# A change to a kernel

A Trainium2 kernel in Tile for eight cores. Each change is traced through the code before it is run; then its result is given, and at the end why.

## The inputs

From the reference program:

~~~python
D_MODEL = 2048
BATCH = 1
SEQ = 512
DEPTH = 1
CHUNK = 64
Q_BLOCK = 128
SB_HEAD_DIM = 64
SB_WIDTH = D_MODEL // 2
SB_HEADS = SB_WIDTH // SB_HEAD_DIM
CONV_GROUP_DIM = 64
CONV_WIDTH = D_MODEL // 4
CONV_GROUPS = CONV_WIDTH // CONV_GROUP_DIM
CONV_KERNEL = 31
SG_HEAD_DIM = 128
SG_WIDTH = D_MODEL // 4
SG_HEADS = SG_WIDTH // SG_HEAD_DIM
SG_CHUNK = 128
D_MIX = SB_WIDTH + CONV_WIDTH + SG_WIDTH
D_IN_PROJ = 3 * SB_WIDTH + 2 * CONV_WIDTH + 2 * SG_WIDTH
D_FF = ((8 * D_MODEL // 3 + 255) // 256) * 256
FFN_CONV_KERNEL = 3
EPS = 1e-6
kernel_name = 'hybrid_sb_conformer_sgmlp_block'
_first_inputs = setup_float32
_narrow_inputs = setup_float32
~~~

The reference program's inputs, by name, type and shape, before any split over the cores:

~~~text
x: bfloat16 [1, 512, 2048]
mix_norm: bfloat16 [1, 2048]
w_in: bfloat16 [1, 2048, 5120]
conv_w: bfloat16 [1, 31, 512]
conv_b: bfloat16 [1, 512]
conv_ln_g: bfloat16 [1, 512]
conv_ln_b: bfloat16 [1, 512]
sg_v_norm: bfloat16 [1, 512]
sg_w: bfloat16 [1, 4, 128, 128]
sg_b: bfloat16 [1, 4, 128]
merge_norm: bfloat16 [1, 2048]
w_out: bfloat16 [1, 2048, 2048]
ffn_norm: bfloat16 [1, 2048]
w_gate: bfloat16 [1, 2048, 5632]
w_up: bfloat16 [1, 2048, 5632]
ffn_conv_w: bfloat16 [1, 3, 5632]
ffn_conv_b: bfloat16 [1, 5632]
w_down: bfloat16 [1, 5632, 2048]
final_norm: bfloat16 [2048]
~~~

## The kernel

This version passes the check below. Parts that the changes do not touch are left out, as marked.

~~~python
from concourse import mybir
import concourse.bass as bass
from contextlib import ExitStack
BF = mybir.dt.bfloat16
F32 = mybir.dt.float32
F32R = mybir.dt.float32r
ACT = mybir.ActivationFunctionType
ALU = mybir.AluOpType
AX = mybir.AxisListType
ET = mybir.EngineType
EPS = 1e-6
KT = 16
CH = 256
PAD = 16
def input_shard_spec():
    a = ("core_a", "core_b", "hbm")
    return {
        "x": (None, a, None),
        "w_gate": (None, None, a),
        "w_up": (None, None, a),
        "w_down": (None, a, None),
        "w_out": (None, None, a),
# ... lines 23 to 30 left out
class Merge:
    LAT = 0.17
    def __init__(self, banks=8):
        self.free = {}
        self.events = {}
        self.chains = []
        self.banks = banks
    def add(self, prio, gen):
        self.chains.append([prio, len(self.chains), gen, 0.0, None, None, None])
# ... lines 40 to 57 left out
    def run(self):
        live = [c for c in self.chains if self._advance(c)]
        while live:
            cand = []
            for c in list(live):
# ... lines 63 to 72 left out
                if step[0] == "X":
                    ts = [max(c[3] + self.LAT, self.free.get(e, 0.0)) for e in "AD"]
                    k = 0 if ts[0] + step[1] <= ts[1] + step[2] else 1
                    cand.append((ts[k], c[0], c[1], c, "AD"[k], step[1 + k]))
                    continue
                if len(step) > 2 and step[2] > self.banks - (c[0] >= 10) * (step[2] > 0):
                    continue
                same = c[5] == "P" and step[0] == "P"
                t = max(c[3] if same else c[3] + self.LAT, self.free.get(step[0], 0.0))
                cand.append((t, c[0], c[1], c, step[0], step[1]))
            if not live:
                break
            assert cand, [(c[0], c[4]) for c in live]
            best = min(cand, key=lambda e: e[:3])
            limit = best[0] + best[5] * (1.0 if best[1] >= 10 and best[4] != "P" else 0.6)
            best = min((e for e in cand if e[4] == best[4] and e[0] <= limit), key=lambda e: (e[1], e[0], e[2]))
            t, c, eng, dur = best[0], best[3], best[4], best[5]
            step = c[4]
# ... lines 91 to 93 left out
            if step[0] == "X":
                c[6] = eng
            elif len(step) > 2:
                self.banks -= step[2]
            if not self._advance(c):
                live.remove(c)
def kernel(tc, ins, outs):
    nc = tc.nc
    out = outs[0]
    V, S, T, G, SY = nc.vector, nc.scalar, nc.tensor, nc.gpsimd, nc.sync
    groups = [list(range(8))]
    S.preload_act_table_set("natural_log_exp_and_others")
    pid = nc.partition_id()
    head = pid // 2
    par = pid % 2
    with tc.sbuf_pool(name="cst", bufs=1) as cp, tc.sbuf_pool(name="wts", bufs=1) as wp, \
            tc.sbuf_pool(name="act", bufs=1) as ap, tc.sbuf_pool(name="tmp", bufs=2) as tp, \
            tc.psum_pool(name="ps", bufs=8) as pp, ExitStack() as late:
        stg = ExitStack()
        sa = stg.enter_context(tc.sbuf_pool(name="sa", bufs=1))
        late.enter_context(tc.manual_schedule(engines={ET.PE, ET.Activation, ET.DVE, ET.Pool, ET.SP}))
        def ps(name, dt=F32, n=512):
            return pp.tile([128, n], dt, name=name, tag="ps")
        x_in, w_in = ins["x"], ins["w_in"]
        xown = sa.tile([128, 1024], BF, name="xown")
        xt = sa.tile([64, 8, 256], BF, name="xt")
        stg0 = sa.tile([16, 128], BF, name="stg0")
        stg1 = sa.tile([36, 64], BF, name="stg1")
        stg2 = sa.tile([4, 128], BF, name="stg2")
        stg3 = sa.tile([24, 128], BF, name="stg3")
        gv = cp.tile([128, 128], BF, name="gv")
        sgb = cp.tile([128, 128], BF, name="sgb")
        sgw = sa.tile([128, 128], BF, name="sgw")
        fg8 = sa.tile([8, 256], BF, name="fg8")
        r_cw, r_cb, r_lg, r_lb, r_mc, NR = 1, 0, 32, 33, 34, 35
        r_fn, r_ms, r_mg = 0, 2, 3
        G.memset(stg3[:], 0.0)
        def ld(out_, in_):
            return SY.dma_start(out=out_, in_=in_)
        def new_w(name):
            return sa.tile([128, KT, 128], BF, name=name)
        def ld_w(w, o, c, n):
            return ld(w[:, :, o:o + n], w_in[0, :, bass.ds(c, n)].rearrange("(k p) c -> p k c", p=128))
        w_cv, w_q, w_k, w_u, w_v, w_vv = (new_w(f"w{i}") for i in range(6))
        fcw, fcb = ins["ffn_conv_w"], ins["ffn_conv_b"]
# ... lines 139 to 146 left out
        ld(stg1[r_mc:r_mc + 1, :], ins["merge_norm"][0:1, bass.ds(pid * 64 + 1024, 64)])
        ld(stg2[r_fn:r_fn + 2, :], ins["ffn_norm"][0].rearrange("(k p) -> k p", p=128))
        ld(sgw[:], ins["sg_w"][0, bass.ds(head, 1), :, :].rearrange("o i j -> (o i) j"))
        ld(stg2[r_ms:r_ms + 1, :], ins["merge_norm"][0:1, bass.ds(pid * 128, 128)])
        ld(stg2[r_mg:r_mg + 1, :], ins["merge_norm"][0:1, bass.ds(head * 128 + 1536, 128)])
        def ld_q(h):
            return ld(w_q[:, 8 * h:8 * h + 8, :], w_in[0, 1024 * h:1024 * h + 1024, bass.ds(pid * 128, 128)].rearrange("(k p) c -> p k c", p=128))
        ld_q(0)
        recent = []
        def bulk(out_, in_):
            d = SY.dma_start(out=out_, in_=in_)
            if len(recent) >= 2:
                tc.add_manual_dep(d.ins, recent[-2].ins.name,
                                  mybir.DependencyInfo(mybir.DependencyClass.Sync, mybir.DependencyReason.DATA),
                                  reason="bound the bulk loads in flight")
            recent.append(d)
            return d
        xo = ap.tile([64, 8, 256], BF, name="xo")
        wo_a = wp.tile([128, 8, 256], BF, name="wo_a")
        wo_b = wp.tile([128, 4, 256], BF, name="wo_b")
        wo_c = wp.tile([128, 4, 256], BF, name="wo_c")
        wo = ins["w_out"]
        wg = [wp.tile([128, KT, n], BF, name=f"wg{i}") for i, n in enumerate((384, 320))]
        wu = [wp.tile([128, KT, n], BF, name=f"wu{i}") for i, n in enumerate((384, 320))]
        def loads():
            yield ("ev", "gate")
            d = ld_q(1)
            tc.add_manual_dep(d.ins, hsent[-1].ins.name,
                              mybir.DependencyInfo(mybir.DependencyClass.Sync, mybir.DependencyReason.DATA),
                              reason="the exchange of h goes first")
            ld_w(w_k, 0, pid * 128 + 1024, 128)
            ld_w(w_u, 0, head * 128 + 4096, 128)
            ld(gv[:], ins["sg_v_norm"][0:1, bass.ds(head * 128, 128)].to_broadcast([128, 128]))
            ld(sgb[:], ins["sg_b"][0, bass.ds(head, 1), :].to_broadcast([128, 128]))
            ld_w(w_v, 0, head * 128 + 4608, 128)
            ld_w(w_vv, 0, pid * 128 + 2048, 128)
            ld(xt[:], x_in[0].rearrange("t (s c) -> t s c", s=8))
            yield ("set", "xo0")
            for k in range(3):
                ld(stg3[5 * k:5 * k + 5, :], fcw[0, k, 0:640].rearrange("(j p) -> j p", p=128))
            ld(stg3[15:18, 0:64], fcw[0, :, 640:704])
            ld(stg3[18:23, :], fcb[0, 0:640].rearrange("(j p) -> j p", p=128))
            ld(stg3[23:24, 0:64], fcb[0:1, 640:704])
            ld(fg8[:], ins["final_norm"].rearrange("(b c) -> b c", c=256))
            bulk(wo_b[:], wo[0, 1024:1536, :].rearrange("(p f) c -> p f c", f=4))
            bulk(wo_c[:], wo[0, 1536:2048, :].rearrange("(k p) c -> p k c", p=128))
            bulk(wo_a[:], wo[0, 0:1024, :].rearrange("(k p) c -> p k c", p=128))
            for i, (c0, n) in enumerate(((0, 384), (384, 320))):
                for w, nm in ((wg, "w_gate"), (wu, "w_up")):
                    for q in range(4):
                        bulk(w[i][:, 4 * q:4 * q + 4, :],
                             ins[nm][0, 512 * q:512 * q + 512, c0:c0 + n].rearrange("(k p) c -> p k c", p=128))
            yield ("set", "loads")
        ident = cp.tile([128, 128], BF, name="ident")
        G.memset(ident[:], 1.0)
        G.affine_select(out=ident[:], in_=ident[:], pattern=[[-1, 128]], compare_op=ALU.is_equal, fill=0.0, base=0, channel_multiplier=1)
        identf = cp.tile([128, 128], F32, name="identf")
        m2c = sa.tile([128, 128], F32, name="m2c")
# ... lines 205 to 207 left out
        epsc = cp.tile([128, 1], F32, name="epsc")
        G.memset(epsc[:], EPS)
        zeroc = cp.tile([128, 1], F32, name="zeroc")
        G.memset(zeroc[:], 0.0)
        m16 = cp.tile([128, 8, 16], F32, name="m16")
        sel = cp.tile([128, 8 * 144], BF, name="sel")
        gT = cp.tile([128, 16], F32, name="gT")
        cc_ = cp.tile([128, 28], F32, name="cc_")
        rsx = cp.tile([128, 2], F32, name="rsx")
        rs2b = [ap.tile([128, CH], F32, name=f"rs2b{c}") for c in range(2)]
        hs = [sa.tile([128, 512], BF, name=f"hs{c}") for c in range(2)]
        hsent = []
        dC0 = ap.tile([128, 8, 516], BF, name="dC0")
        cv_ = cp.tile([128, 36], F32, name="cv_")
        coef = cp.tile([128, 32], F32, name="coef")
        toep = sa.tile([128, 32, 64], BF, name="toep")
        bcen = cp.tile([128, 1], F32, name="bcen")
        sgwT = cp.tile([128, 128], BF, name="sgwT")
        fg = cp.tile([128, 256], F32, name="fg")
        fg2 = cp.tile([128, 256], F32, name="fg2")
        hTs = [ap.tile([128, 8, 512], BF, name=f"hT{c}") for c in range(2)]
        hT = [h[:].rearrange("p r (k t) -> p r k t", k=8) for h in hTs]
        qT = [ap.tile([128, CH], BF, name=f"qT{c}") for c in range(2)]
        kT = [ap.tile([128, CH], BF, name=f"kT{c}") for c in range(2)]
        vv = [ap.tile([128, 2, 128], BF, name=f"vv{c}") for c in range(2)]
        ht = ap.tile([128, PAD + 256], BF, name="ht")
        G.memset(ht[:, 0:PAD], 0.0)
        pS = [ap.tile([128, CH], BF, name=f"pS{c}") for c in range(2)]
        pG = [ap.tile([128, 128], BF, name=f"pG{c}") for c in range(2)]
        pB = [ap.tile([64, CH], BF, name=f"pB{c}") for c in range(2)]
        dS = [ap.tile([128, 8, CH], BF, name=f"dS{c}") for c in range(2)]
        dG = [ap.tile([128, 8, 128], BF, name=f"dG{c}") for c in range(2)]
        dB = [ap.tile([128, 4, CH], BF, name=f"dB{c}") for c in range(2)]
        halo = [ap.tile([128, 6, 2], F32, name=f"halo{c}") for c in range(3)]
        G.memset(halo[0][:], 0.0)
        cstack = [None]
        cc = None
        sems = []
        def open_cc(n, dests):
            nonlocal cc, sems
            if cstack[0] is not None:
                cstack[0].close()
            cstack[0] = ExitStack()
            cc = cstack[0].enter_context(tc.collective(replica_groups=groups, sems=n, shared_outs=dests))
            sems = list(cc.sems)
        def send(out_, src, **kw):
            s = sems.pop(0)
            inc = cc.remote_dma_broadcast_einops(out_, src, remote_sem=s, **kw)
            cc.wait_inc(s, inc, acquire=[out_])
        def rsqrt_(out_, in_, tmp, scale=1.0):
            S.activation(tmp, in_, ACT.Ln, bias=epsc[0:in_.shape[0]], scale=scale)
            S.activation(out_, tmp, ACT.Exp, scale=-0.5)
        def cpy(e, out_, in_, scale=None):
            if e == "A":
                S.activation(out_, in_, ACT.Copy, scale=1.0 if scale is None else scale)
            elif scale is None:
                V.tensor_copy(out_, in_)
            else:
                V.tensor_scalar(out_, in_, scale, None, ALU.mult)
        def mf(n):
            return n / 1950.0
        def mm(n):
            return n / 1950.0
        def col(r):
            return cc_[:, r:r + 1]
        open_cc(10, [d[:] for d in [xo] + hTs + dB + dG + dS + [dC0]])
        neg = cp.tile([128, 128], BF, name="neg")
        G.memset(neg[:], 0.0)
        G.affine_select(out=neg[:], in_=neg[:], pattern=[[1, 128]], compare_op=ALU.is_gt, fill=-1e38, base=0, channel_multiplier=-1)
        trif = sa.tile([128, 128], F32, name="trif")
        G.memset(trif[:], -1.0)
        G.affine_select(out=trif[:], in_=trif[:], pattern=[[-1, 128]], compare_op=ALU.is_ge, fill=0.0, base=0, channel_multiplier=1)
        tri = cp.tile([128, 128], F32R, name="tri")
        negonef = sa.tile([128, 128], F32, name="negonef")
        G.memset(negonef[:], -1.0)
        negone = cp.tile([128, 128], F32R, name="negone")
        ones = cp.tile([128, 128], BF, name="ones")
        G.memset(ones[:], 1.0)
        j128 = cp.tile([128, 128], BF, name="j128")
        G.memset(j128[:], 1.0 / 128)
        bm = cp.tile([128, 128], BF, name="bm")
# ... lines 289 to 291 left out
        cbm = sa.tile([128, 128], F32, name="cbm")
        cmat = sa.tile([128, 64], F32, name="cmat")
        m8 = cp.tile([128, 128], F32, name="m8")
# ... lines 295 to 297 left out
        sel8 = cp.tile([8, 128], BF, name="sel8")
        G.memset(sel8[:], 1.0)
        G.affine_select(out=sel8[:], in_=sel8[:], pattern=[[0, 16], [1, 8]], compare_op=ALU.is_equal, fill=0.0, base=0, channel_multiplier=-1)
        sel16 = cp.tile([8, 128], BF, name="sel16")
        G.memset(sel16[:], 1.0)
        G.affine_select(out=sel16[:], in_=sel16[:], pattern=[[1, 8], [0, 16]], compare_op=ALU.is_equal, fill=0.0, base=0, channel_multiplier=-1)
        def prep():
            yield ("at", 3.9)
            yield ("P", 0.1, 1)
            w = ps("warm", F32, 512)
# ... lines 308 to 318 left out
            V.tensor_copy(identf[:], ident[:])
            V.tensor_tensor(cbm[:], identf[:], bm[:], ALU.subtract)
            V.tensor_tensor(cmat[:], cbm[:, 0:64], cbm[:, 64:128], ALU.add)
            V.memset(coef[:], 0.0)
# ... lines 323 to 342 left out
            for i in (0, 16):
# ... lines 344 to 346 left out
                if i == 0:
                    hsent.append(g)
                    yield ("set", "gate")
            yield ("set", "toep")
            yield ("at", 17.0)
            yield ("P", 0.2, 1)
            p3 = ps("wps", BF, 1024)
# ... lines 354 to 361 left out
            T.transpose(p4[:, 0:4], stg2[:], ident[0:4, 0:4])
            yield ("D", 0.1)
            V.tensor_copy(cc_[:, 0:4], p4[:, 0:4])
            yield ("free", 1)
            yield ("set", "cc")
            yield ("ev", "loads")
            yield ("at", 46.0)
            yield ("P", 0.2, 1)
            p4 = ps("cps", BF, 1024)
            T.transpose(p4[:, 0:24], stg3[:], ident[0:24, 0:24])
            yield ("P", 0.2, 1)
            p5 = ps("fgps")
            T.matmul(p5[:, 0:256], lhsT=sel8[:], rhs=fg8[:], start=True, stop=True)
            yield ("D", 0.1)
            V.tensor_copy(cc_[:, 4:28], p4[:, 0:24])
# ... lines 377 to 382 left out
            p5 = ps("fgps")
            T.matmul(p5[:, 0:256], lhsT=sel16[:], rhs=fg8[:], start=True, stop=True)
            yield ("D", 0.35)
            V.tensor_copy(fg2[:], p5[:, 0:256])
            yield ("free", 1)
            yield ("set", "fg")
            yield ("at", 75.0)
            yield ("D", 0.6)
            V.tensor_reduce(m16[:, 0, :], identf[:].rearrange("p (b t) -> p t b", t=16), AX.X, ALU.add)
            V.tensor_copy(m16[:, 1:8, :], m16[:, 0:1, :].to_broadcast([128, 7, 16]))
            V.memset(sel[:], 0.0)
            V.tensor_copy(sel[:].rearrange("p (b x) -> p b x", x=144)[:, :, 0:16], m16[:])
            yield ("set", "sel")
        def xnorm():
            yield ("at", 3.5)
            yield ("A", 1.0)
            xn = sa.tile([128, 1024], BF, name="xn")
# ... lines 400 to 409 left out
            yield ("D", 0.4)
            V.tensor_scalar(xn[:], xown[:], rsx[:, 1:2], None, ALU.mult)
            yield ("ev", "gT")
            yield ("P", 1.0, 1)
# ... lines 414 to 429 left out
        def harrive(h):
            yield ("ev", f"tx_hs{h}")
            yield ("at", (12.7, 15.7)[h])
            yield ("set", f"hT{h}")
        def xsel(c):
            yield ("ev", "hT1", *(["pu0"] if c else []))
            xs = sa.tile([128, KT, 128], BF, name="xs", tag="xs")
            xs_t[c] = xs
            for h in range(2):
                yield ("D", 0.35)
                V.tensor_copy(xs[:, 8 * h:8 * h + 8, :].rearrange("p k (r t) -> p r k t", r=2), hT[h][:, bass.ds(par * 2 + 4 * c, 2), :, :])
            yield ("set", f"xs{c}")
        def hk(c, k):
            return hT[k // 8][:, 4 * c:4 * c + 4, k % 8, :]
        xs_t = {}
        def acc(p, w, lhs, rhs, n, first=True):
            for k4 in range(0, KT, 4):
                if k4 % 8 == 0:
                    yield ("ev", f"hT{k4 // 8}")
                yield ("P", 4 * mm(n)) if k4 else ("P", 4 * mm(n), 1 if first else 0)
                if k4 == 0 and first:
                    p.append(ps(w))
                for k in range(k4, k4 + 4):
                    T.matmul(p[0][:, 0:n] if first else p[0][:, 128:128 + n],
                             lhsT=lhs(k), rhs=rhs(k), start=k == 0, stop=k == KT - 1)
        def proj(c, w, name):
            p = []
            yield from acc(p, name, lambda k: w[:, k, :], lambda k: hk(c, k), CH)
            return p[0]
        def qkv(c, at):
            yield ("at", at)
            p = yield from proj(c, w_q, "qps")
            yield ("set", f"pq{c}")
            e = yield ("X", 0.36, 0.36)
            cpy(e, qT[c][:], p[:, 0:CH], 0.125)
            yield ("free", 1)
            yield ("set", f"q{c}")
        def kproj(c, at):
            yield ("at", at)
            p = yield from proj(c, w_k, "kps")
            yield ("set", f"pk{c}")
            e = yield ("X", 0.36, 0.36)
            cpy(e, kT[c][:], p[:, 0:CH])
            yield ("free", 1)
            yield ("set", f"k{c}")
        def vproj(c, at):
# ... lines 476 to 480 left out
            vT = tp.tile([128, CH], BF, name="vT", tag="sqb", bufs=3)
# ... lines 482 to 491 left out
        def att_head(c, h, st):
# ... lines 493 to 514 left out
            for b, blk in enumerate(banks):
                o = tot[b]
                yield ("D", 0.12 + o / 960)
                e1 = tp.tile([128, 512], F32, name="e1", tag="e1", bufs=6)
# ... lines 519 to 526 left out
            for b, blk in enumerate(banks):
                o = tot[b]
                yield ("D", 0.12 + o / 960)
                spt = tp.tile([128, 512], F32R, name="spt", tag="e1", bufs=6)
# ... lines 531 to 545 left out
            for b, blk in enumerate(banks):
                o = tot[b]
                yield ("A", 0.16 + o / 1400)
                w_ = tp.tile([128, 512], BF, name="w_", tag="w_", bufs=4)
# ... lines 550 to 563 left out
        def att_tail(c, st):
            yield ("ev", f"av{c}0", f"av{c}1", "cc")
            ops = st["ops"]
            yield ("A", 0.36)
            sq = tp.tile([128, CH], BF, name="asq", tag="sqb", bufs=3)
            S.activation(sq[:], ops[:, 0:CH], ACT.Square)
            yield ("P", mm(CH) + 0.1, 1)
            mps = ps("mps")
            T.matmul(mps[:, 0:CH], lhsT=bm[:], rhs=sq[:], start=True, stop=True)
            rs = tp.tile([128, CH], F32, name="ars", tag="t1", bufs=4)
            yield ("A", 0.85)
            rsqrt_(rs[:], mps[:, 0:CH], rs[:])
            yield ("D", 0.42)
            V.scalar_tensor_tensor(pS[c][:], ops[:, 0:CH], col(r_ms), rs[:], ALU.mult, ALU.mult)
            yield ("free", 2)
            yield ("set", f"pS{c}")
        def conv(c, at):
# ... lines 581 to 584 left out
            e = tp.tile([64, CH], F32, name="ce", tag="t1", bufs=4)
# ... lines 586 to 604 left out
            sq = tp.tile([128, 128], BF, name="csq", tag="csq")
# ... lines 606 to 610 left out
            rs = tp.tile([128, 128], F32, name="crs", tag="crs")
# ... lines 612 to 614 left out
            yn = tp.tile([128, 128], F32, name="cyn", tag="cyn")
            V.scalar_tensor_tensor(yn[:], y[:, 0:128], bcen[:], rs[:], ALU.add, ALU.mult)
            V.tensor_scalar(yn[:], yn[:], cv_[:, r_lg:r_lg + 1], cv_[:, r_lb:r_lb + 1], ALU.mult, ALU.add)
            e2 = tp.tile([128, 128], F32, name="ce2", tag="ce2")
# ... lines 619 to 627 left out
            sq2 = tp.tile([128, 128], BF, name="csq2", tag="csq")
# ... lines 629 to 633 left out
            rs2 = tp.tile([128, 128], F32, name="crs2", tag="crs")
# ... lines 635 to 641 left out
        def sgu(c, at):
# ... lines 643 to 651 left out
            g = tp.tile([128, CH], F32, name="gg", tag="gg", bufs=2)
            e = tp.tile([128, CH], F32, name="ge", tag="t1", bufs=4)
# ... lines 654 to 657 left out
            V.tensor_tensor(g[:], g[:], x, ALU.mult)
            V.tensor_scalar(g[:], g[:], -25.0, None, ALU.max)
            yield ("A", 1.25)
            S.activation(e[:], g[:], ACT.Exp, scale=-1.5957691216057308)
# ... lines 662 to 667 left out
            sq = tp.tile([128, 128], BF, name="gsq", tag="gsq")
            ss = tp.tile([128, 2], F32, name="gss", tag="gss")
            S.activation(sq[:], g[:, 128:256], ACT.Square, accum_out=ss[:, 0:1])
            rsqrt_(ss[:, 1:2], ss[:, 0:1], ss[:, 0:1], 1.0 / 128)
            yield ("D", 0.26)
            vn = tp.tile([128, 128], BF, name="vn", tag="vn")
            V.scalar_tensor_tensor(vn[:], g[:, 128:256], ss[:, 1:2], gv[:], ALU.mult, ALU.mult)
            yield ("ev", "sgwT")
            yield ("P", 0.12, 1)
# ... lines 677 to 679 left out
            y = tp.tile([128, 128], F32, name="gy", tag="gy")
# ... lines 681 to 684 left out
            sq2 = tp.tile([128, 128], BF, name="gsq2", tag="gsq")
# ... lines 686 to 690 left out
            rs = tp.tile([128, 128], F32, name="grs", tag="crs")
            rsqrt_(rs[:], m2[:, 0:128], rs[:])
            yield ("ev", "cc")
            yield ("D", 0.26)
            V.scalar_tensor_tensor(pG[c][:], y[:], col(r_mg), rs[:], ALU.mult, ALU.mult)
            yield ("free", 1)
            yield ("set", f"sg{c}")
        late_t = {"dC": [dC0], "pC": [ap.tile([128, 516], BF, name=f"pC{c}") for c in range(2)],
                  "x1t": [ap.tile([128, 256], F32, name=f"x1t{t}") for t in range(3)],
                  "rs2b": rs2b}
        def switch():
            yield ("ev", "pq1", "pk1", "pv1", "pc1", "pu1", "conv1", "loads", "tx_xo0")
            stg.close()
            sb = late.enter_context(tc.sbuf_pool(name="sb", bufs=1, reuse_waits="tile"))
            L = late_t
            L["act"] = [sb.tile([128, 6, CH], BF, name=f"act{c}") for c in range(2)]
            L["dR"] = [hTs[0][:, :, 256 * t:256 * t + 256] for t in range(2)] + [d[:] for d in dS]
            L["dO"] = [hTs[1][:, :, 256 * t:256 * t + 256] for t in range(2)]
            L["dO"] += [dC0[:, :, 256 * t:256 * t + 256] for t in range(2)]
            L["dC"].append(sb.tile([128, 8, 516], BF, name="dC1"))
            L["wgu"] = sb.tile([128, KT, 128], BF, name="wgu")
            L["pt"] = [sb.tile([128, 2048], BF, name=f"pt{t}") for t in range(2)] * 2
            L["wd"] = [sb.tile([128, 2048], BF, name=f"wd{j}") for j in range(6)]
            G.memset(L["wd"][5][64:128, :], 0.0)
            for c in range(2):
                G.memset(L["act"][c][64:128, 5, :], 0.0)
            yield ("set", "sb")
        def loads2():
            yield ("ev", "upd")
            for j in range(6):
                n = 128 if j < 5 else 64
                d = bulk(late_t["wd"][j][0:n, :], ins["w_down"][0, 128 * j:128 * j + n, :])
                if j == 0:
                    tc.add_manual_dep(d.ins, hsent[-1].ins.name,
                                      mybir.DependencyInfo(mybir.DependencyClass.Sync, mybir.DependencyReason.DATA),
                                      reason="the exchanges go first")
            yield ("set", "wd")
        def comm():
            yield ("set", "cc1")
            yield ("ev", "sb", *[f"tx_{k}{c}" for k in ("hs", "conv", "sg", "pS") for c in range(2)], "tx_pC0", "tx_xo0")
            open_cc(2, [late_t["dC"][1][:], dB[0][:]])
            yield ("set", "cc2")
            yield ("ev", "tx_pC1", "tx_x13", "up05", "wo11")
            open_cc(11, [dC0[:]] + [d[:] for d in hTs + dS])
            yield ("set", "cc3")
        def sender(k, kind, c):
            yield ("ev", f"cc{k}", f"{kind}{c}")
            yield ("G", 0.1)
            tx(kind, c)
            yield ("set", f"tx_{kind}{c}")
        def arrive(kind, c, lat):
            yield ("ev", f"tx_{kind}{c}")
            yield ("lat", lat)
            yield ("set", f"rx_{kind}{c}")
        def tx(kind, c):
            if kind == "hs":
                send(hTs[c][:], hs[c][:], repeat="R p f -> S p R f")
            elif kind == "x1":
                send(dB[0][:, 0, :], dB[1][:, 0, :], rearrange="R (S t) c -> S (R t) c")
            elif kind == "xo":
                send(xo[:], xt[:], rearrange="R t S c -> S t R c")
            elif kind == "conv":
                send(dB[c][:], pB[c][:], repeat="R (a b) t -> S (R a) b t", sizes={"b": 4})
            elif kind == "sg":
                send(dG[c][:], pG[c][:], repeat="R p f -> S p R f")
            elif kind == "pS":
                send(dS[c][:], pS[c][:], repeat="R p f -> S p R f")
            elif kind == "pC":
                send(late_t["dC"][c][:], late_t["pC"][c][:], repeat="R p f -> S p R f")
            elif kind == "pt3":
                send(late_t["dR"][3][:, 2 * c:2 * c + 2, :],
                     late_t["pt"][3][:, 512 * c:512 * c + 512].rearrange("p (b c) -> p b c", c=256),
                     rearrange="R (S t) b c -> S (R t) b c")
            elif kind == "po" and c == 3:
                send(late_t["dO"][c], po_t[c][:], repeat="R (b t) c -> S (t b) R c", sizes={"b": 8})
            elif kind == "pt":
                send(late_t["dR"][c], late_t["pt"][c][:].rearrange("p (b c) -> p b c", c=256),
                     rearrange="R (S t) b c -> S (t b) R c")
            else:
                send(late_t["dO"][c], po_t[c][:], repeat="R p c -> S p R c")
        po_t, fps = {}, {}
        def wout(c):
            L = late_t
            yield ("ev", f"rx_conv{c}", f"rx_sg{c}", "loads")
            pw = []
            for m in range(2):
                cs = slice(128 * m, 128 * m + 128)
                yield ("P", 10 * mm(CH), 1)
                p = ps("wop")
                pv = p[:, 0:CH]
                pw.append(p)
                for t in range(4):
                    T.matmul(p[:, 64 * t:64 * t + 64], lhsT=xo[:, 4 * c + t, cs], rhs=ident[0:64, 0:64],
                             start=t == 0, stop=False, skip_group_check=True)
                for f in range(4):
                    T.matmul(pv, lhsT=wo_b[:, f, cs], rhs=dB[c][:, f, :], start=False, stop=False, skip_group_check=True)
                for h in range(4):
                    T.matmul(pv, lhsT=wo_c[:, h, cs], rhs=dG[c][:, 2 * h:2 * h + 2, :],
                             start=False, stop=False, skip_group_check=True)
            yield ("ev", f"rx_pS{c}")
            for m in range(2):
                cs = slice(128 * m, 128 * m + 128)
                yield ("P", 8 * mm(CH))
                for r in range(8):
                    T.matmul(pw[m][:, 0:CH], lhsT=wo_a[:, r, cs], rhs=dS[c][:, r, :], start=False, stop=r == 7, skip_group_check=True)
                yield ("set", f"wo{c}{m}")
            yield ("lat", -0.6)
            sqs, x1f = [], []
            for m in range(2):
                yield ("A", 0.36)
                sq = tp.tile([128, CH], BF, name="wsq", tag="sqb", bufs=3)
                S.activation(sq[:], pw[m][:, 0:CH], ACT.Square)
                sqs.append(sq)
                yield ("lat", -0.4)
                e = yield ("X", 0.36, 0.36)
                cpy(e, L["pC"][c][:, 256 * m:256 * m + 256], pw[m][:, 0:CH], col(r_fn + m))
            yield ("P", 0.2, 1)
            sp = ps("ssp")
            for t in range(2):
                for m in range(2):
                    T.matmul(sp[:, t:t + 1], lhsT=sqs[m][:, 128 * t:128 * t + 128], rhs=ones[:, 0:1], start=m == 0, stop=m == 1)
            yield ("D", 0.25)
            V.tensor_copy(L["pC"][c][:, 512:514], sp[:, 0:2])
            V.tensor_tensor(L["pC"][c][:, 514:516], sp[:, 0:2], L["pC"][c][:, 512:514], ALU.subtract)
            yield ("free", 1)
            yield ("set", f"pC{c}")
            for m in range(2):
                e = yield ("X", 0.36, 0.36)
                f = tp.tile([128, CH], F32, name="x1f", tag="t1", bufs=4)
                cpy(e, f[:], pw[m][:, 0:CH])
                x1f.append(f)
                yield ("free", 1)
            for t in range(2):
# ... lines 824 to 828 left out
                last = 2 * c + t == 3
                cpy(e, dB[1][:, 0, :] if last else L["x1t"][2 * c + t][:], p[:, 0:256])
                yield ("free", 1)
                yield ("set", "x13" if last else f"x1t{2 * c + t}")
        def scale(c):
            L = late_t
            yield ("ev", f"tx_pC{c}")
            yield ("lat", 4.8)
            ss = tp.tile([128, 2], F32, name="fss", tag="fss")
            yield ("D", 0.15)
            V.tensor_reduce(ss[:], L["dC"][c][:, :, 512:516].rearrange("p r (l t) -> p t r l", l=2), AX.XY, ALU.add)
            yield ("A", 0.4)
            rsqrt_(ss[:], ss[:], ss[:], 1.0 / 2048)
            yield ("D", 0.3)
            dg = tp.tile([128, CH], F32R, name="dg", tag="t1", bufs=4)
            for t in range(2):
                V.tensor_scalar(dg[:, 128 * t:128 * t + 128], identf[:], ss[:, t:t + 1], -1.0, ALU.mult, ALU.mult)
            yield ("P", 0.45, 1)
            p = ps("rsp")
            T.matmul(p[:, 0:CH], lhsT=negone[:], rhs=dg[:], start=True, stop=True)
            yield ("D", 0.36)
            V.tensor_copy(L["rs2b"][c][:], p[:, 0:CH])
            yield ("free", 1)
            yield ("set", f"rs2b{c}")
        def wslice(w, j):
            return w[j // 3], 128 * (j % 3)
        def wgu():
            yield ("ev", "sb")
            yield ("at", 74.0)
            for o, w in ((0, wg), (64, wu)):
                yield ("D", 0.6)
                V.tensor_copy(late_t["wgu"][:, :, o:o + 64], w[1][:, :, 256:320])
            yield ("set", "wgu")
        def up_pe(c):
            L = late_t
            yield ("ev", f"tx_pC{c}")
            yield ("lat", 4.6)
            def hk(k):
                return L["dC"][c][:, k // 2, 256 * (k % 2):256 * (k % 2) + 256]
            for j in range(6):
                if j == 5:
                    yield ("ev", "wgu")
                gu = []
                for w in ((wg, wu) if j < 5 else (None,)):
                    for k4 in range(0, KT, 4):
                        yield ("P", 4 * mf(CH)) if k4 else ("P", 4 * mf(CH), 1)
                        if k4 == 0:
                            gu.append(ps("fps"))
                        for k in range(k4, k4 + 4):
                            if w is None:
                                lhs = L["wgu"][:, k, :]
                            else:
                                wt_, o = wslice(w, j)
                                lhs = wt_[:, k, o:o + 128]
                            T.matmul(gu[-1][:, 0:CH], lhsT=lhs, rhs=hk(k), start=k == 0, stop=k == KT - 1)
                fps[c, j] = gu
                yield ("set", f"up{c}{j}")
        def up_post(c):
            L = late_t
            yield ("ev", f"rs2b{c}", "cf", "sb")
            for j in range(6):
                n = 128 if j < 5 else 64
                yield ("ev", f"up{c}{j}")
                gu = fps[c, j]
                gpv = gu[0][0:n, 0:CH]
                upv = gu[1][:, 0:CH] if j < 5 else gu[0][64:128, 0:CH]
                rs = L["rs2b"][c]
                yield ("D", 0.5)
                gs = tp.tile([128, 2 + CH], F32, name="gs", tag="gs", bufs=3)
                V.tensor_copy(gs[0:n, 0:2], halo[c][0:n, j, :])
                g = V.tensor_tensor(gs[0:n, 2:2 + CH], gpv, rs[0:n, :], ALU.mult)
                if c == 0 and j == 1:
                    hsent.append(g)
                    yield ("set", "upd")
                yield ("A", 0.31)
                fw = [5 * k + j if j < 5 else 15 + k for k in range(3)]
                fw = [cc_[0:n, 4 + r:5 + r] for r in fw]
                cv = tp.tile([128, CH], F32, name="cv", tag="cv", bufs=2)
                S.activation(cv[0:n, :], gs[0:n, 2:2 + CH], ACT.Identity,
                             bias=cc_[0:n, 22 + j:23 + j], scale=fw[2])
                yield ("lat", -0.45)
                yield ("D", 0.4)
                V.tensor_copy(halo[c + 1][0:n, j, :], gs[0:n, CH:CH + 2])
                u = tp.tile([128, CH], F32, name="fu", tag="fu", bufs=2)
                V.tensor_tensor(u[0:n, :], upv, rs[64 if n == 64 else 0:128, :], ALU.mult)
                yield ("free", len(gu))
                yield ("D", 0.9)
                for k in (1, 0):
                    V.scalar_tensor_tensor(cv[0:n, :], gs[0:n, k:k + CH], fw[k], cv[0:n, :], ALU.mult, ALU.add)
                e = gs[0:n, 0:CH]
                V.tensor_scalar(e, cv[0:n, :], -40.0, None, ALU.max)
                yield ("A", 1.0)
                S.activation(e, e, ACT.Exp, scale=-1.0)
                S.activation(e, e, ACT.Ln, bias=1.0)
                S.activation(e, e, ACT.Exp, scale=-1.0)
                yield ("lat", -1.0)
                yield ("D", 0.3)
                V.tensor_tensor(u[0:n, :], u[0:n, :], cv[0:n, :], ALU.mult)
                yield ("lat", 0.6)
                yield ("D", 0.3)
                V.tensor_tensor(L["act"][c][0:n, j, :], u[0:n, :], e, ALU.mult)
            yield ("set", f"act{c}")
        def down(t):
            L = late_t
# ... lines 933 to 950 left out
        def down_post(t):
            L = late_t
# ... lines 953 to 970 left out
        def final(t):
            L = late_t
            if t < 3:
                yield ("ev", f"tx_pt{t}")
                yield ("lat", 1.9)
                p = tp.tile([128, 256], F32, name="rsum", tag="fu", bufs=2)
# ... lines 977 to 979 left out
            else:
                yield ("ev", "sel", "tx_x13", "dq30")
                yield ("P", mf(256), 1)
                p = ps("rps")
                T.matmul(p[:, 0:256], lhsT=ident[:], rhs=dB[0][:, 0, :], start=True, stop=False)
                for b in range(8):
                    if b % 2 == 0:
                        yield ("ev", f"tx_pt3{b // 2}", "dq33")
                        yield ("lat", 0.5 if b < 6 else 1.8)
                        yield ("P", 2 * mf(256))
                    T.matmul(p[:, 0:256], lhsT=sel[:, 128 * b:128 * b + 128], rhs=L["dR"][t][:, b, :], start=False, stop=b == 7)
            yield ("ev", "fg")
            sq = tp.tile([128, 256], BF, name="osq", tag="sqb", bufs=3)
            ss = tp.tile([128, 2], F32, name="oss", tag="oss")
            yield ("A", 0.5)
            S.activation(sq[:], p[:, 0:256], ACT.Square, accum_out=ss[:, 0:1])
            yield ("P", 0.1, 1)
            p2 = ps("rp2")
            T.matmul(p2[:, 0:1], lhsT=m8[:] if t < 3 else m16[:].rearrange("p b t -> p (b t)"), rhs=ss[:, 0:1], start=True, stop=True)
            yield ("A", 0.4)
            rsqrt_(ss[:, 1:2], p2[:, 0:1], ss[:, 1:2], 1.0 / 2048)
            po = tp.tile([128, 256], BF, name="po", tag="po")
            po_t[t] = po
            yield ("D", 0.4)
            V.scalar_tensor_tensor(po[:], p[:, 0:256], ss[:, 1:2], (fg if t < 3 else fg2)[:], ALU.mult, ALU.mult)
            yield ("free", 1 if t < 3 else 2)
            yield ("set", f"po{t}")
            yield ("ev", f"tx_po{t}")
            yield ("lat", 3.5)
            yield ("S", 0.1)
            SY.dma_start(
                out=out[0, 128 * t:128 * t + 128, :].rearrange("(r t) (b c) -> (t b) r c", r=8, c=256),
                in_=L["dO"][t])
            yield ("set", f"st{t}")
        mg = Merge()
        mg.add(0, prep())
        mg.add(0, xnorm())
        for c in range(2):
# ... lines 1018 to 1020 left out
            mg.add(pr - 1, xsel(c))
            mg.add(pr, conv(c, 9.4))
            mg.add(pr, qkv(c, 12.3))
            mg.add(pr, kproj(c, 20.5))
            mg.add(pr, sgu(c, 27.0))
            mg.add(pr, vproj(c, 29.6))
            for h in range(2):
                mg.add(pr, att_head(c, h, st))
            mg.add(pr, att_tail(c, st))
        mg.add(0, comm())
        for k, kind, cs in ((1, "hs", (0, 1)), (1, "xo", (0,)), (1, "conv", (0, 1)), (1, "sg", (0, 1)), (1, "pS", (0, 1)), (1, "pC", (0,)), (2, "pC", (1,)), (2, "x1", (3,)),
                            (3, "pt", (0, 1, 2)), (3, "pt3", range(4)), (3, "po", range(4))):
            for c in cs:
                mg.add(0, sender(k, kind, c))
        for c in range(2):
            for kind, lat in (("conv", 4.5), ("sg", 4.5), ("pS", 4.8)):
                mg.add(0, arrive(kind, c, lat))
        mg.add(0, loads())
        mg.add(0, loads2())
        mg.add(0, switch())
        mg.add(2, wout(0))
        mg.add(14, wout(1))
        mg.add(20, wgu())
        for c in range(2):
            mg.add(9, scale(c))
# ... lines 1046 to 1055 left out
~~~

## The check

Each version is built for the chip and then run in the instruction-level simulator with its race detector on. The run must end, and the outputs must be finite and agree with the reference within bounds. A version can fail by a data race, a semaphore race, a deadlock, NaN or inf, wrong values, a read of memory that it has not written, or a refusal by the build. The simulator fills memory that was never written with NaN and refuses most reads of bytes that still belong to an earlier tile. Tile gives a tile its slot at its first write; tiles of one tag take their slots in the order in which the code first writes them, while other ready work may be reordered; a deadlock over slots is found when the kernel is built.

## Change 1, to the kernel above

~~~diff
--- before.py
+++ after.py
@@ -217,7 +217,9 @@
         rs2b = [ap.tile([128, CH], F32, name=f"rs2b{c}") for c in range(2)]
         hs = [sa.tile([128, 512], BF, name=f"hs{c}") for c in range(2)]
         hsent = []
-        dC0 = ap.tile([128, 8, 516], BF, name="dC0")
+        dC0 = [ap.tile([128, 8, 256], BF, name=f"dC0{m}") for m in range(2)]
+        dCs = [ap.tile([128, 8, 4], BF, name=f"dCs{c}") for c in range(2)]
+        pCs = [ap.tile([128, 4], BF, name=f"pCs{c}") for c in range(2)]
         cv_ = cp.tile([128, 36], F32, name="cv_")
         coef = cp.tile([128, 32], F32, name="coef")
         toep = sa.tile([128, 32, 64], BF, name="toep")
@@ -270,7 +272,7 @@
             return n / 1950.0
         def col(r):
             return cc_[:, r:r + 1]
-        open_cc(10, [d[:] for d in [xo] + hTs + dB + dG + dS + [dC0]])
+        open_cc(12, [d[:] for d in [xo] + hTs + dB + dG + dS + dC0 + [dCs[0]]])
         neg = cp.tile([128, 128], BF, name="neg")
         G.memset(neg[:], 0.0)
         G.affine_select(out=neg[:], in_=neg[:], pattern=[[1, 128]], compare_op=ALU.is_gt, fill=-1e38, base=0, channel_multiplier=-1)
@@ -365,7 +367,7 @@
             yield ("free", 1)
             yield ("set", "cc")
             yield ("ev", "loads")
-            yield ("at", 46.0)
+            yield ("at", 60.0)
             yield ("P", 0.2, 1)
             p4 = ps("cps", BF, 1024)
             T.transpose(p4[:, 0:24], stg3[:], ident[0:24, 0:24])
@@ -695,7 +697,7 @@
             V.scalar_tensor_tensor(pG[c][:], y[:], col(r_mg), rs[:], ALU.mult, ALU.mult)
             yield ("free", 1)
             yield ("set", f"sg{c}")
-        late_t = {"dC": [dC0], "pC": [ap.tile([128, 516], BF, name=f"pC{c}") for c in range(2)],
+        late_t = {"dC": [dC0], "pC": [[ap.tile([128, 256], BF, name=f"pC{c}{m}") for m in range(2)] for c in range(2)],
                   "x1t": [ap.tile([128, 256], F32, name=f"x1t{t}") for t in range(3)],
                   "rs2b": rs2b}
         def switch():
@@ -706,8 +708,8 @@
             L["act"] = [sb.tile([128, 6, CH], BF, name=f"act{c}") for c in range(2)]
             L["dR"] = [hTs[0][:, :, 256 * t:256 * t + 256] for t in range(2)] + [d[:] for d in dS]
             L["dO"] = [hTs[1][:, :, 256 * t:256 * t + 256] for t in range(2)]
-            L["dO"] += [dC0[:, :, 256 * t:256 * t + 256] for t in range(2)]
-            L["dC"].append(sb.tile([128, 8, 516], BF, name="dC1"))
+            L["dO"] += [d[:] for d in dC0]
+            L["dC"].append([sb.tile([128, 8, 256], BF, name=f"dC1{m}") for m in range(2)])
             L["wgu"] = sb.tile([128, KT, 128], BF, name="wgu")
             L["pt"] = [sb.tile([128, 2048], BF, name=f"pt{t}") for t in range(2)] * 2
             L["wd"] = [sb.tile([128, 2048], BF, name=f"wd{j}") for j in range(6)]
@@ -727,11 +729,11 @@
             yield ("set", "wd")
         def comm():
             yield ("set", "cc1")
-            yield ("ev", "sb", *[f"tx_{k}{c}" for k in ("hs", "conv", "sg", "pS") for c in range(2)], "tx_pC0", "tx_xo0")
-            open_cc(2, [late_t["dC"][1][:], dB[0][:]])
+            yield ("ev", "sb", *[f"tx_{k}{c}" for k in ("hs", "conv", "sg", "pS") for c in range(2)], "tx_pCs0", "tx_pCb0", "tx_xo0")
+            open_cc(4, [d[:] for d in late_t["dC"][1] + [dCs[1], dB[0]]])
             yield ("set", "cc2")
-            yield ("ev", "tx_pC1", "tx_x13", "up05", "wo11")
-            open_cc(11, [dC0[:]] + [d[:] for d in hTs + dS])
+            yield ("ev", "tx_pCs1", "tx_pCb1", "tx_x13", "up05", "wo11")
+            open_cc(11, [d[:] for d in dC0 + hTs + dS])
             yield ("set", "cc3")
         def sender(k, kind, c):
             yield ("ev", f"cc{k}", f"{kind}{c}")
@@ -755,8 +757,11 @@
                 send(dG[c][:], pG[c][:], repeat="R p f -> S p R f")
             elif kind == "pS":
                 send(dS[c][:], pS[c][:], repeat="R p f -> S p R f")
-            elif kind == "pC":
-                send(late_t["dC"][c][:], late_t["pC"][c][:], repeat="R p f -> S p R f")
+            elif kind in ("pCa", "pCb"):
+                m = kind == "pCb"
+                send(late_t["dC"][c][m][:], late_t["pC"][c][m][:], repeat="R p f -> S p R f")
+            elif kind == "pCs":
+                send(dCs[c][:], pCs[c][:], repeat="R p f -> S p R f")
             elif kind == "pt3":
                 send(late_t["dR"][3][:, 2 * c:2 * c + 2, :],
                      late_t["pt"][3][:, 512 * c:512 * c + 512].rearrange("p (b c) -> p b c", c=256),
@@ -803,17 +808,18 @@
                 sqs.append(sq)
                 yield ("lat", -0.4)
                 e = yield ("X", 0.36, 0.36)
-                cpy(e, L["pC"][c][:, 256 * m:256 * m + 256], pw[m][:, 0:CH], col(r_fn + m))
+                cpy(e, L["pC"][c][m][:], pw[m][:, 0:CH], col(r_fn + m))
+                yield ("set", f"pC{'ab'[m]}{c}")
             yield ("P", 0.2, 1)
             sp = ps("ssp")
             for t in range(2):
                 for m in range(2):
                     T.matmul(sp[:, t:t + 1], lhsT=sqs[m][:, 128 * t:128 * t + 128], rhs=ones[:, 0:1], start=m == 0, stop=m == 1)
             yield ("D", 0.25)
-            V.tensor_copy(L["pC"][c][:, 512:514], sp[:, 0:2])
-            V.tensor_tensor(L["pC"][c][:, 514:516], sp[:, 0:2], L["pC"][c][:, 512:514], ALU.subtract)
-            yield ("free", 1)
-            yield ("set", f"pC{c}")
+            V.tensor_copy(pCs[c][:, 0:2], sp[:, 0:2])
+            V.tensor_tensor(pCs[c][:, 2:4], sp[:, 0:2], pCs[c][:, 0:2], ALU.subtract)
+            yield ("free", 1)
+            yield ("set", f"pCs{c}")
             for m in range(2):
                 e = yield ("X", 0.36, 0.36)
                 f = tp.tile([128, CH], F32, name="x1f", tag="t1", bufs=4)
@@ -832,11 +838,11 @@
                 yield ("set", "x13" if last else f"x1t{2 * c + t}")
         def scale(c):
             L = late_t
-            yield ("ev", f"tx_pC{c}")
-            yield ("lat", 4.8)
+            yield ("ev", f"tx_pCs{c}")
+            yield ("lat", 3.6)
             ss = tp.tile([128, 2], F32, name="fss", tag="fss")
             yield ("D", 0.15)
-            V.tensor_reduce(ss[:], L["dC"][c][:, :, 512:516].rearrange("p r (l t) -> p t r l", l=2), AX.XY, ALU.add)
+            V.tensor_reduce(ss[:], dCs[c][:].rearrange("p r (l t) -> p t r l", l=2), AX.XY, ALU.add)
             yield ("A", 0.4)
             rsqrt_(ss[:], ss[:], ss[:], 1.0 / 2048)
             yield ("D", 0.3)
@@ -861,26 +867,31 @@
             yield ("set", "wgu")
         def up_pe(c):
             L = late_t
-            yield ("ev", f"tx_pC{c}")
-            yield ("lat", 4.6)
+            yield ("ev", f"rx_pCa{c}")
             def hk(k):
-                return L["dC"][c][:, k // 2, 256 * (k % 2):256 * (k % 2) + 256]
+                return L["dC"][c][k % 2][:, k // 2, :]
             for j in range(6):
                 if j == 5:
                     yield ("ev", "wgu")
                 gu = []
-                for w in ((wg, wu) if j < 5 else (None,)):
-                    for k4 in range(0, KT, 4):
-                        yield ("P", 4 * mf(CH)) if k4 else ("P", 4 * mf(CH), 1)
-                        if k4 == 0:
-                            gu.append(ps("fps"))
-                        for k in range(k4, k4 + 4):
-                            if w is None:
-                                lhs = L["wgu"][:, k, :]
-                            else:
-                                wt_, o = wslice(w, j)
-                                lhs = wt_[:, k, o:o + 128]
-                            T.matmul(gu[-1][:, 0:CH], lhsT=lhs, rhs=hk(k), start=k == 0, stop=k == KT - 1)
+                ws = (wg, wu) if j < 5 else (None,)
+                ks = list(range(0, KT, 2)) + list(range(1, KT, 2))
+                order = [(wi, k4) for k4 in range(0, KT, 4) for wi in range(len(ws))] if j == 0 else \
+                    [(wi, k4) for wi in range(len(ws)) for k4 in range(0, KT, 4)]
+                for wi, k4 in order:
+                    w = ws[wi]
+                    if j == 0 and k4 == 8 and wi == 0:
+                        yield ("ev", f"rx_pCb{c}")
+                    yield ("P", 4 * mf(CH)) if k4 else ("P", 4 * mf(CH), 1)
+                    if k4 == 0:
+                        gu.append(ps("fps"))
+                    for k in ks[k4:k4 + 4]:
+                        if w is None:
+                            lhs = L["wgu"][:, k, :]
+                        else:
+                            wt_, o = wslice(w, j)
+                            lhs = wt_[:, k, o:o + 128]
+                        T.matmul(gu[wi][:, 0:CH], lhsT=lhs, rhs=hk(k), start=k == 0, stop=k == KT - 1)
                 fps[c, j] = gu
                 yield ("set", f"up{c}{j}")
         def up_post(c):
@@ -1028,12 +1039,12 @@
                 mg.add(pr, att_head(c, h, st))
             mg.add(pr, att_tail(c, st))
         mg.add(0, comm())
-        for k, kind, cs in ((1, "hs", (0, 1)), (1, "xo", (0,)), (1, "conv", (0, 1)), (1, "sg", (0, 1)), (1, "pS", (0, 1)), (1, "pC", (0,)), (2, "pC", (1,)), (2, "x1", (3,)),
+        for k, kind, cs in ((1, "hs", (0, 1)), (1, "xo", (0,)), (1, "conv", (0, 1)), (1, "sg", (0, 1)), (1, "pS", (0, 1)), (1, "pCa", (0,)), (1, "pCb", (0,)), (1, "pCs", (0,)), (2, "pCa", (1,)), (2, "pCb", (1,)), (2, "pCs", (1,)), (2, "x1", (3,)),
                             (3, "pt", (0, 1, 2)), (3, "pt3", range(4)), (3, "po", range(4))):
             for c in cs:
                 mg.add(0, sender(k, kind, c))
         for c in range(2):
-            for kind, lat in (("conv", 4.5), ("sg", 4.5), ("pS", 4.8)):
+            for kind, lat in (("conv", 4.5), ("sg", 4.5), ("pS", 4.8), ("pCa", 3.4), ("pCb", 4.2)):
                 mg.add(0, arrive(kind, c, lat))
         mg.add(0, loads())
         mg.add(0, loads2())
~~~

### Trace

1. The hunks, in order.
- `dC0` becomes two `[128, 8, 256]` tiles. New `dCs[c]` is `[128, 8, 4]` and new `pCs[c]` is `[128, 4]`, all in pool `ap`.
- `open_cc(10)` becomes `open_cc(12)`, with `dC0 + [dCs[0]]` among its destinations.
- The second timed block of `prep` moves from `("at", 46.0)` to `("at", 60.0)`. It reads `stg3` and `fg8`.
- `pC` becomes four `[128, 256]` tiles. `dO[2:4]` are the whole `dC0` tiles, and `dC1` is split in two.
- `comm` waits on `tx_pCs`/`tx_pCb`; the second collective goes from 2 to 4 semaphores.
- `tx` gets kinds `pCa`, `pCb` and `pCs`.
- `wout` sets `pCa`, `pCb` and `pCs` separately.
- `scale` reads `dCs`. `up_pe` starts on `rx_pCa` and takes even k, then odd k; for j = 0 it alternates two PSUM tiles.
- Sender and arrival lists are extended.

2. Semaphores. Does each `sems.pop(0)` have one to take? First collective: hs 2, xo 1, conv 2, sg 2, pS 2, and pCa0, pCb0, pCs0 make 12. Second: pCa1, pCb1, pCs1 and x1 make 4. Third: pt 3, pt3 4, po 4 make 11. Every count matches its `open_cc`, and each transfer has its own semaphore.

3. Can a collective close before `pCa` is sent, since `comm` names only `tx_pCs0` and `tx_pCb0`? In `wout`, `pCa0` is set in trip m = 0 and `pCb0` in trip m = 1, after another A step and another X step. Both senders have priority 0 on "G", and `pCa`'s was added first. The choice goes by `(e[1], e[0], e[2])`: priority, time, index. `pCa` is ready sooner, or ties and has the lower index. It is therefore sent first, and `tx_pCb0` implies it. The second collective behaves alike.

4. Payload of `pCs`. The copy writes columns 0:2 and the subtraction 2:4, so all four are written before `("set", f"pCs{c}")`. The subtraction has one PSUM input and one SBUF input, and its output is SBUF; that keeps the Trainium skill's limit of one PSUM tensor input for VectorE. Eight sources each write 8 bytes per partition at a distinct R. The Trainium skill warns that a transfer below 512 bytes makes the DMA engine read, modify and write. That leaves a chip-level doubt about neighbouring slots. The destination bytes themselves are disjoint.

5. Values in `scale`. `dCs[c][:]` is `[128, 8, 4]`; `"p r (l t) -> p t r l"` with l = 2 gives hi and lo for t = 0 and t = 1, summed over r and l. These are the elements that columns 512:516 held before, so the sum is unchanged.

6. k mapping in `up_pe`. `ks` is 0, 2, ..., 14, 1, 3, ..., 15. `hk(0)` is `dC[c][0][:, 0, :]`, `hk(14)` is `dC[c][0][:, 7, :]`, `hk(1)` is `dC[c][1][:, 0, :]`, and `hk(15)` is `dC[c][1][:, 7, :]`. The old slice put k // 2 as source and k % 2 as half, so weights still meet the right rows. `start` falls at k = 0, issued first, and `stop` at k = 15, issued last.

7. PSUM at j = 0. The order is (0,0), (1,0), (0,4), (1,4), (0,8), and so on. `gu` is filled at the first two entries, so `gu[wi]` exists at every use. Two groups are open at once, but each is a separate 2 KiB tile, so one `first_mm` cannot clear the other's bits. Before (0,8), `rx_pCb` is awaited, and ks[8:12] = 1, 3, 5, 7 are the first odd reads. For j = 5, `order` has one weight and four entries. The `yield`s claim one bank per new tile, and `up_post` frees `len(gu)`, which is 2 or 1. This closes.

8. Reuse of `dC0`. The third collective opens only after `up05`, emitted after all reads of `dC0` by up 0. `dO[2]` and `dO[3]` are `[128, 8, 256]` views, the same shape as before. `dCs[0]` is in no later destination list, so `scale(0)` cannot lose its bytes to a later exchange.

9. Space. In `ap`: before, 8256 + 2 x 1032 = 10320 bytes; after, 8192 + 2 x 64 + 4 x 512 = 10368, plus two small `pCs`. `sb` shrinks by 64 bytes. Growth in `ap` is 64 bytes; the full total cannot be formed.

10. The moved `at`. Who owns `stg3` and `fg8` at time 60? Both come from `sa`: `stg3 = sa.tile([24, 128], ...)`, `fg8 = sa.tile([8, 256], ...)`. Pool `sa` sits in `stg`, which `switch` closes with `stg.close()`, then opens `sb` with `reuse_waits="tile"`. `switch` waits for `"pq1", "pk1", "pv1", "pc1", "pu1", "conv1", "loads", "tx_xo0"`. Neither `"fg"` nor any other event set by that block is in the list. Only schedule time holds the reads ahead of the close.

11. When does `switch` fire? h arrives at 15.7. The starts are 9.4 (conv), 12.3 (q), 20.5 (k), 27.0 (sgu) and 29.6 (v) for both c. A 256-column projection costs 16 x 256 / 1950 = 2.1, so the equivalent of five per c comes to about 21 on PE from about 13. `wgu`, which needs `sb`, is set for 74.0. It serves j = 5, and five trips of up 0 at 4.2 each put their start near 53. The c = 1 projections must also precede attention 1, `wout(1)` and an exchange. Everything points to `switch` between about 40 and 55. Time 46 can precede it; 60 most likely follows it. The exact time needs left-out lines of `conv`, `vproj`, `sgu` and `att_head`.

12. Consequence. After the close, `switch` at once emits `G.memset` into `act` and `wd[5]`, and the bytes of `sa` pass to `sb` tiles. At 60, `T.transpose(p4[:, 0:24], stg3[:], ...)` and the matmuls with `rhs=fg8[:]` read tiles whose pool is gone. New tiles' waits cover accesses recorded before the release, not this later one. The likely result is a read of bytes that belong to another tile, or a build refusal of the released tile.

13. Weighing. The split exchange, its semaphores, the k order and the PSUM groups all close. The moved block remains: no printed event orders the `stg3` and `fg8` reads before `stg.close()`, and the timing estimate puts them after it. The forecast is a failure by reading given-up memory, with doubt because the switch time is estimated and the builder's treatment of the late read is not printed.

Verdict before the run: it reads memory that it has not written, or goes out of bounds (chance of passing: 42 in 100).

### Result

The version deadlocked.

~~~text
concourse.bass_interp.DeadlockException: Deadlock detected!
Core 0, ins I-894, BassTilePoolBoundary (release boundary of pool sa) from kernel.py::705 deadlocked waiting for instruction I-1099, InstMatmult from kernel.py::373 to complete in instruction I-894
Core 0, ins I-894, BassTilePoolBoundary (release boundary of pool sa) from kernel.py::705 deadlocked waiting for instruction I-1101, InstMatmult from kernel.py::376 to complete in instruction I-894
Core 0, ins I-894, BassTilePoolBoundary (release boundary of pool sa) from kernel.py::705 deadlocked waiting for instruction I-1113, InstMatmult from kernel.py::386 to complete in instruction I-894
Core 0, ins I-894, BassTilePoolBoundary (release boundary of pool sa) from kernel.py::705 deadlocked waiting for instruction I-1962, BassTileRelease from test.py::544 to start in instruction I-894
Core 0, ins I-894, BassTilePoolBoundary (release boundary of pool sa) from kernel.py::705 deadlocked waiting for instruction I-1958, BassTileRelease from test.py::544 to start in instruction I-894
Core 0, ins I-895, BassTilePoolBoundary (alloc boundary of pool sb) from kernel.py::706 deadlocked waiting for instruction I-894, BassTilePoolBoundary (release boundary of pool sa) from kernel.py::705 to start in instruction I-895
Core 0, ins I-911, InstMemset from kernel.py::716 deadlocked waiting for instruction I-895, BassTilePoolBoundary (alloc boundary of pool sb) from kernel.py::706 to complete in instruction I-911
Core 0, ins I-912, InstMemset from kernel.py::718 deadlocked waiting for instruction I-895, BassTilePoolBoundary (alloc boundary of pool sb) from kernel.py::706 to complete in instruction I-912
Core 0, ins I-912, InstMemset from kernels/tile_own_
~~~

## Trying a fix

Steps 10 to 12 found it: the release of `sa` at 705 (I-894) waits for I-1099, I-1101 and I-1113, emitted later by the moved block of `prep`. The repair can order them first; adding `"fg"` to `switch` does so and keeps 60.0. The message is cut.

~~~diff
--- before.py
+++ after.py
@@ -702,5 +702,5 @@
                   "rs2b": rs2b}
         def switch():
-            yield ("ev", "pq1", "pk1", "pv1", "pc1", "pu1", "conv1", "loads", "tx_xo0")
+            yield ("ev", "pq1", "pk1", "pv1", "pc1", "pu1", "conv1", "loads", "tx_xo0", "fg")
             stg.close()
             sb = late.enter_context(tc.sbuf_pool(name="sb", bufs=1, reuse_waits="tile"))
~~~

`"fg"` is set after the last `fg8` matmul, so every printed late read of `sa` is emitted before `stg.close()`, and the boundary waits only for earlier work. `prep` needs nothing from `sb`. The risk is that `sb` now comes after 60: `up_post` and the second collective wait for it, and PSUM banks could run out in `Merge`. About four spare microseconds per trip of `up_pe` make that unlikely. A hidden second fault in the split exchange also remains possible. Chance of passing: 83 in 100.

The patched version passed the check.

The run confirms that waiting for `"fg"` removes the wait cycle; the patched version was not run on a chip. The patch cures the fault and keeps 60.0, but `sb` now opens only after that block. Restoring 46.0 beside the new wait could ease this, untested. "Steps 10 to 12 found it" overstates step 12, which forecast lost bytes. "About four spare microseconds per trip" is false: 32 x 256 / 1950 = 4.2 is PE work.

## Why change 1 failed

The releases of a pool's tiles depend on all their accessors, later ones included, so under `manual_schedule` a reader emitted after the close, and queued behind work that needs the bytes of the closed pool, makes a wait cycle. Before the change, only the schedule time placed the block ahead of `stg.close()`; no printed event did. The message as printed does not show the edge that closes the cycle; it likely runs through PE order: the late reads stand behind work that depends on `sb`, directly or through sends queued on Pool after its memsets.

On a chip. The build stops while the instructions are being ordered, so no program exists and nothing reaches a chip.

The trace in hindsight. Steps 10 and 11 reached the real place. Step 12 went wrong: "New tiles' waits cover accesses recorded before the release, not this later one." That was assumed. A late reader delays the release rather than reading lost bytes. With engines named in `manual_schedule(engines={ET.PE, ...})`, a release emitted ahead of its last reader should have been followed as a wait cycle, giving a deadlock as the forecast instead of a read of given-up memory. Step 13 repeats step 12's error in its conclusion.

Step 11's order, the close before the moved block, is confirmed by the instruction ids; its clock times are not shown by them. Step 1 miscounts the moved block: after `("at", 3.9)` and `("at", 17.0)` it is the third printed timed block of `prep`, not the second, which does not touch the argument. The patched version passed with the split exchange, its semaphore counts and its k order as the change made them, which agrees with steps 2 to 8.

To carry over. When a change delays a block in a kernel that closes a tile pool midway, list every tile of that pool that the block reads or writes and check that the closer waits for the block; under a manual schedule an access emitted after the close can make the pool's release wait for it in a cycle.
